# Decoder step: windowed attention, state-space branch, routed experts, final norm

A Trainium2 kernel in raw Bass, and a series of changes to it. Each change is traced through the code, then its result is given.

The kernel runs a decoder step over 256 prompt tokens and 32 sample tokens, held as three row tiles. The sync engine loads data, the tensor engine projects, transposes and multiplies into the eight banks of `ps`, and the scalar and vector engines evacuate the results, which they and the gpsimd engine transform. After attention, the state-space branch and the router, `run_experts` walks 32 expert places in blocks of 32 tokens, with weight pieces in 20 rotating slots. Banks 0 to 4 carry the residual, the second bias and the expert sums until the final norm. Order between engines comes from hand-placed semaphore counts, with `link` joining dependent instructions within one engine.

## The inputs

The reference program's inputs, by name, type and shape:

~~~text
x_prompt: float32 [1, 256, 1024]
x_sample: float32 [8, 4, 1024]
cache_k: float32 [1, 8, 1024, 8, 64]
cache_v: float32 [1, 8, 1024, 8, 64]
state_ssm_re: float32 [1, 8, 32, 64]
state_ssm_im: float32 [1, 8, 32, 64]
norm_mix_g: float32 [1, 1024]
w_in: float32 [1, 1024, 2048]
attn_out_norm_g: float32 [1, 512]
ssm_a_re: float32 [1, 32, 64]
ssm_a_im: float32 [1, 32, 64]
ssm_log_dt: float32 [1, 32]
ssm_b_re: float32 [1, 32, 64, 16]
ssm_b_im: float32 [1, 32, 64, 16]
ssm_c_re: float32 [1, 32, 16, 64]
ssm_c_im: float32 [1, 32, 16, 64]
ssm_d: float32 [1, 32, 16]
w_glu: float32 [1, 512, 512]
b_glu: float32 [1, 512]
ssm_out_norm_g: float32 [1, 512]
w_out: float32 [1, 1024, 1024]
norm_ffn_g: float32 [1, 1024]
w_router: float32 [1, 1024, 32]
b_router: float32 [1, 32]
w_moe1: float32 [1, 32, 1024, 2048]
b_moe1: float32 [1, 32, 2048]
w_moe2: float32 [1, 32, 1024, 1024]
b_moe2: float32 [1, 32, 1024]
norm_final_g: float32 [1024]
~~~

## The kernel

This version passes the check below. Parts that the changes do not touch are left out, as marked.

~~~python
from contextlib import ExitStack
import numpy as np
import concourse.bass as bass
from concourse import mybir
F32 = mybir.dt.float32
I32 = mybir.dt.int32
U32 = mybir.dt.uint32
ALU = mybir.AluOpType
ACT = mybir.ActivationFunctionType
AX = mybir.AxisListType.X
P = 128
D = 1024
J = D // P
SEQ, NB, NSEQ = 256, 8, 4
NS = NB * NSEQ
NTOK = SEQ + NS
TILES = [(0, P), (P, P), (SEQ, NS)]
SERVED = [2, 0, 1]
H, HD = 8, 64
SCALE = HD ** -0.5
PAST = 1024
NEXP, TOPK, DFF = 32, 4, 1024
CAP = 32
NQ = D // (P // CAP)
CHUNKS = -(-NTOK // CAP)
NI = 16
HALF = SEQ // 2
EPS = 1e-5
ALPHA, LIMIT = 1.702, 7.0
NEG = -1e30
TWO_PI = 6.283185307179586
TP_HI = 6.28125
TP_LO = TWO_PI - TP_HI
ROUND = 1.5 * 2.0 ** 23
PI_IN = 3.1415925
G_A = 0.7978845608028654 * 2.0
G_B = 0.044715
NPIECE = 12
NSLOT = 20
TURNS = 5
C_ID, C_GM, C_TRI, C_BP, C_BS, C_IOTA, C_QM = 0, 128, 256, 384, 768, 1600, 1984
C_STACK = 2048
C_TIE, C_PLACE, C_COL = 2080, 2112, 2144
C_ALL = 2146
APART = C_ALL - C_BP
FIXED = 2
def window_bias(delta):
    n = (((delta >= 0) & (delta <= 128)).astype(int)
         + ((delta >= 0) & (delta <= 512) & (delta % 4 == 0))
         + ((delta >= 0) & (delta <= 2048) & (delta % 16 == 0)))
    return np.where(n > 0, np.log(np.maximum(n, 1)), NEG)
def constants():
    c = np.zeros((P, C_ALL), np.float32)
    p = np.arange(P)[:, None]
    f = np.arange(P)[None, :]
    c[:, C_ID:C_ID + P] = p == f
    c[:, C_TRI:C_TRI + P] = p < f
    c[:, C_BP:C_BP + P] = window_bias(p - f)
    c[:, C_BP + P:C_BP + 3 * P] = window_bias(P + p - np.arange(SEQ)[None, :])
    qpos = PAST + p % NSEQ
    r = np.arange(P)
    for rt in range(4):
        c[:, C_BS + rt * P:C_BS + (rt + 1) * P] = window_bias(qpos - (512 + 4 * r + rt)[None, :])
    for half in range(2):
        at = C_BS + 512 + 160 * half
        c[:, at:at + P] = window_bias(qpos - (16 * (r % 32) + r // 32)[None, :])
        s = np.arange(NS)[None, :]
        same = (half * 4 + p // 8 % 4) == s // NSEQ
        c[:, at + P:at + 160] = np.where(same, window_bias(qpos - (PAST + s % NSEQ)), NEG)
    c[:, C_IOTA:C_IOTA + 384] = np.arange(384)
    c[:, C_GM:C_GM + P] = (f // 16) % 2 == p // 64
    k = np.arange(NB * 8)[None, :]
    c[:, C_QM:C_QM + NB * 8] = (k % 8 // 2 == k // 8 % 4) & (k % 2 == p // 64)
    c[:, C_STACK:C_STACK + NEXP] = p % NEXP == np.arange(NEXP)
    e = np.arange(NEXP)
    tie = np.where(e < FIXED, 1e5 * (FIXED - e), NEXP - 1 - e)
    c[:, C_TIE:C_TIE + NEXP] = tie
    c[0:NEXP, C_COL], c[0:NEXP, C_COL + 1] = tie, e
    c[:, C_PLACE:C_PLACE + NEXP] = places()
    return c
def places():
    spread = sorted(range(NEXP - FIXED), key=lambda i: int(format(i + 1, "05b")[::-1], 2))
    rank = list(range(NEXP))
    for r, i in enumerate(spread):
        rank[FIXED + i] = FIXED + r
    return np.array(rank)
def decoder_step(nc, I, O):
    with ExitStack() as ctx:
        def sb(name, shape, dt=F32):
            return ctx.enter_context(nc.sbuf_tensor(name, shape, dt))
        def sem(name):
            return ctx.enter_context(nc.semaphore(name))
# ... lines 93 to 105 left out
        def low_buf(n):
            low_at[0] += n
            return low[:, low_at[0] - n:low_at[0]]
        ident = con[:, C_ID:C_ID + P]
        tri = con[:, C_TRI:C_TRI + P]
        iota = con[:, C_IOTA:C_IOTA + 384]
# ... lines 112 to 124 left out
        def moe_buf(n):
            at[0] += n
            return uni[:, at[0] - n:at[0]]
# ... lines 128 to 167 left out
        PA_LR, PA_LI, PA_RD, PA_TH, PA_R, PA_C, PA_S, PA_AR, PA_AI, PA_FR, PA_FI = range(11)
        s5 = ring[:, 4:6, :].rearrange("p s n -> p (s n)")
        s5_at = [0]
        def s5_buf(n):
            s5_at[0] += n
            return s5[:, s5_at[0] - n:s5_at[0]]
# ... lines 174 to 216 left out
        ps = ctx.enter_context(nc.psum_tensor("ps", [P, 8, 512], F32))
# ... lines 218 to 225 left out
        S = {n: sem("s_" + n) for n in names}
        s_w = [sem(f"s_w{k}") for k in range(NSLOT)]
        NPRM = 11
        def bc(ap, shape):
            return ap.broadcast_to(shape)
        def keys_to(n):
            rt = n % 5
            return kT4[:, :, P * rt:P * rt + P] if rt < 4 else kT1[:, :, 0:P]
        block = ctx.enter_context(nc.Block())
        def slot(turn, k):
            return slots[(NPIECE * turn + k) % NSLOT]
        def landed(turn, k):
            return s_w[(NPIECE * turn + k) % NSLOT]
        def loads(turn, k):
            return 16 * ((NPIECE * turn + k) // NSLOT + 1)
        def piece(e, k):
            if k < 8:
                src = I["w_moe1"][0, bass.ds(e, 1), :, :].rearrange("a (q c m) (g n) -> (a c) q m g n", q=4, m=2, g=2)
                return src[:, k // 2, k % 2]
            src = I["w_moe2"][0, bass.ds(e, 1), :, :].rearrange("a (q c m) n -> (a c) q m n", q=4, m=2)
            return src[:, k - 8]
        def expert_at(eng, place):
            return eng.value_load(names_o[0:1, bass.ds(place, 1)], min_val=0, max_val=NEXP - 1)
        def run_experts(eng, block_of, named=False):
            done = eng.alloc_register()
            eng.reg_mov(done, 0)
            def expert(turn, e, before):
                count = eng.value_load(cnt[0:1, bass.ds(e, 1)], min_val=1, max_val=NTOK)
                name = expert_at(eng, e) if named else None
                with eng.Fori(0, 2 * CAP, CAP) as p:
                    with eng.If(count > p):
                        with eng.Fori(p, 2 * p + CAP, CAP) as o:
                            with eng.If(count > 2 * o - p):
                                with eng.Fori(2 * o - p, 6 * o - 4 * p + CAP, CAP) as c:
                                    with eng.If(count > c):
                                        n = eng.snap(done, min_val=0, max_val=NEXP * CHUNKS)
                                        first = nc.s_assert_within(c, 0, CHUNKS * CAP - CAP, skip_runtime_bounds_check_because="p, o, c of the three loops give 0; 1, 2; 3 to 8 times CAP")
                                        block_of(n, turn, name, before, first)
                                        eng.reg_add(done, done, 1)
            with nc.Fori(0, NEXP // TURNS, engines=[eng.engine], hint_back_edge=eng is nc.tensor) as g:
                for turn in range(TURNS):
                    expert(turn, g * TURNS + turn, g * (16 * TURNS * NPIECE // NSLOT))
            for turn in range(NEXP % TURNS):
                expert(turn, NEXP // TURNS * TURNS + turn, 16 * (NEXP // TURNS * TURNS * NPIECE // NSLOT))
            return eng.snap(done, min_val=NEXP, max_val=NEXP * CHUNKS)
        @block.sync
        def _(sp):
            sp.dma_start(x[:, 0:2, :], I["x_prompt"][0].rearrange("(t p) d -> p t d", p=P)).then_inc(S["x"], 16)
            sp.dma_start(x[0:NS, 2, :], I["x_sample"].rearrange("b t d -> (b t) d")).then_inc(S["x"], 16)
            sp.dma_start(con[:, 0:2 * P], I["con"][:, 0:2 * P]).then_inc(S["con"], 16)
            def small(dst, src):
                sp.dma_start(dst, src).then_inc(S["prm"], 16)
            def late(dst, src):
                sp.dma_start(dst, src).then_inc(S["late"], 16)
            wv = I["w_in"][0].rearrange("(p j) (g n) -> p g j n", j=J, g=4)
            with nc.allow_non_contiguous_dma(reason="parameters of a few hundred words"):
                sp.dma_start(gmx, I["norm_mix_g"][0].rearrange("(p j) -> p j", j=J)).then_inc(S["gmx"], 16)
                small(ld[0:NI, 0:2], I["ssm_log_dt"][0].rearrange("(i g) -> i g", g=2))
                small(par[0:NI, 0:P], I["ssm_a_re"][0].rearrange("(i g) n -> i (g n)", g=2))
                small(par[0:NI, P:2 * P], I["ssm_a_im"][0].rearrange("(i g) n -> i (g n)", g=2))
# ... lines 286 to 303 left out
            def load_cache(name, dst, b, sm):
                c = I[name][0, b].rearrange("r h e -> r (h e)")
                sp.dma_start(dst[:, 0:2048], c[512:1024].rearrange("(p j) n -> p (j n)", j=4)).then_inc(sm, 16)
                lo = c[0:512].rearrange("(i s) n -> s i n", s=16)
                for s in range(4):
                    sp.dma_start(dst[32 * s:32 * s + 32, 2048:2560], lo[s]).then_inc(sm, 16)
            def load_keys(b):
                if b >= 2:
                    sp.wait_ge(S["kt_ps"], 5 * (b - 1))
                load_cache("cache_k", k_cache[:, b % 2, :], b, S[f"kload{b % 2}"])
            def load_values(b):
                load_cache("cache_v", v_cache[:, b % 4, :], b, S[f"vload{b % 4}"])
# ... lines 316 to 334 left out
            for a, nm in enumerate("kv"):
                sp.dma_start(O[nm + "_p"].rearrange("a b (t p) h e -> p (a b t) (h e)", p=P), kv_rows[:, a, 0:2, :]).then_inc(S["out"], 16)
                sp.dma_start(O[nm + "_s"].rearrange("a b t h e -> (a b t) (h e)"), kv_rows[0:NS, a, 2, :]).then_inc(S["out"], 16)
            sp.wait_ge(S["sto"], 1)
            for r, nm in enumerate(("re_p", "im_p")):
# ... lines 340 to 344 left out
            def fill(n):
                turn, k = divmod(n, NPIECE)
                sp.dma_start(slots[n], piece(turn, k)).then_inc(landed(turn, k), 16)
# ... lines 348 to 367 left out
            fill(19)
            sp.wait_ge(S["comb"], 3)
            g_final = I["norm_final_g"].rearrange("(a d) -> a d", a=1)
            sp.dma_start(g_last, g_final.broadcast_to([P, D])).then_inc(S["gff"], 16)
            for q in range(4):
                sp.dma_start(g_quarter[32 * q:32 * q + 32, :], g_final[:, NQ * q:NQ * q + NQ].broadcast_to([NS, NQ])).then_inc(S["gff"], 16)
            def refill(turn, following, k, ahead):
                if k < NPIECE - 1:
                    sp.wait_ge(S["w_used"], ahead * (NPIECE - 1) + (k + 1))
                else:
                    sp.wait_ge(S["out_ps"], ahead + 1)
                later, k2 = divmod(k + NSLOT, NPIECE)
                sp.dma_start(slot(turn, k), piece(following[later - 1], k2)).then_inc(landed(turn, k), 16)
            whole, rest = divmod(NEXP * NPIECE - NSLOT, NPIECE)
            def blocks_ahead(e):
                return sp.value_load(blk_n[0:1, bass.ds(e, 1)], min_val=0, max_val=NEXP * CHUNKS)
# ... lines 384 to 401 left out
            for q in range(4):
                sp.dma_start(O["y_s"].rearrange("b t d -> (b t) d")[:, NQ * q:NQ * q + NQ], y_quarter[32 * q:32 * q + 32, :]).then_inc(S["out"], 16)
            sp.wait_ge(S["out"], 16 * 14)
        @block.gpsimd
        def _(pool):
            chain = [0]
            def link(ins):
                chain[0] += 1
                ins.then_inc(S["chain_p"], 1)
                pool.wait_ge(S["chain_p"], chain[0])
# ... lines 412 to 438 left out
            def tq(n):
                return smp[:, n, :].rearrange("p (i b) -> p i b", i=NI)
# ... lines 441 to 488 left out
            pool.memset(posm, -1.0)
            pool.memset(gate, 0.0).then_inc(S["swc"], 1)
            pool.memset(xs, 0.0).then_inc(S["zero"], 1)
        @block.scalar
        def _(act):
            chain = [0]
            A = act.activation
# ... lines 496 to 502 left out
            def features_out(j):
                act.wait_ge(S["xT_ps"], j + 1)
                A(accT[:, j, :], ps[:, 4 + j % 4, 0:NTOK], ACT.Copy, scale=gmx[:, j:j + 1]).then_inc(S["xT_a"], 1)
            act.wait_ge(S["prm"], 16 * NPRM)
            A(ld[0:NI, 0:2], ld[0:NI, 0:2], ACT.Exp).then_inc(S["dt"], 1)
# ... lines 508 to 526 left out
            act.wait_ge(S["proj_ev"], 16)
            A(kT1[:, :, P:P + NS], qkvu[:, 4:8, SEQ:], ACT.Copy).then_inc(S["kown"], 1)
            for n in range(6):
                a, t = divmod(n, 3)
# ... lines 531 to 533 left out
            def key_tile(n):
                act.wait_ge(S["kt_ps"], n + 1)
                if n >= 5:
                    act.wait_ge(S["sc"], n // 5)
                A(keys_to(n), ps[:, 4 + n % 2, :].rearrange("p (c n) -> p c n", c=4), ACT.Copy).then_inc(S["ktA"], 1)
            def keys_out(b):
                for n in range(5 * b, 5 * b + 5):
                    if b < 4 or n % 2 == 0:
                        key_tile(n)
            def sample_exp(half):
                act.wait_ge(S["nms"], half + 1)
                A(p_s[half], s_s, ACT.Exp, bias=st[:, 73:74], accum_out=st[:, 74:75]).then_inc(S["exs"], 1)
            def prompt_exp(hh):
                b = hh % 2
                act.wait_ge(S["nm"], hh + 1)
                A(prb[:, b, 0:P], scb[:, b, 0:P], ACT.Exp, bias=st[:, 12 + 2 * b:13 + 2 * b], accum_out=st[:, 16 + 2 * b:17 + 2 * b])
                A(prb[:, b, P:], scb[:, b, P:], ACT.Exp, bias=st[:, 13 + 2 * b:14 + 2 * b], accum_out=st[:, 17 + 2 * b:18 + 2 * b]).then_inc(S["ex"], 1)
            def prompt_out(hh):
                act.wait_ge(S["pt_ps"], hh + 1)
                A(ptb[:, hh % 2, :], ps[:, 6 + hh % 2, 0:3 * P], ACT.Copy).then_inc(S["pt"], 1)
            def probs_out(half):
                act.wait_ge(S["pts_ps"], half + 1)
                A(p_T[:, 0:512], ps[:, 0, :], ACT.Copy)
                A(p_T[:, 512:640], ps[:, 1, 0:P], ACT.Copy)
                A(p_T[0:NS, 640:768], ps[0:NS, 1, P:2 * P], ACT.Copy).then_inc(S["pts"], 1)
            def rows_of(half):
                act.wait_ge(S["pv"], half + 1)
                A(o_s[half], ps[:, 2, :], ACT.Copy).then_inc(S["o_ev"], 1)
# ... lines 562 to 598 left out
            def pairs(bank):
                return ps[:, bank, :].rearrange("p (a n) -> p a n", a=2)
            def early_out(jj):
                act.wait_ge(S["hT_ps"], jj + 1)
                A(accT[:, 2 * jj:2 * jj + 2, 0:P], pairs(jj)[:, :, 0:P], ACT.Copy)
                A(accT[:, 2 * jj:2 * jj + 2, SEQ:], pairs(jj)[:, :, P:P + NS], ACT.Copy).then_inc(S["xT_a"], 1)
            for k, t in enumerate(SERVED):
                n = TILES[t][1]
# ... lines 607 to 616 left out
            act.wait_ge(S["hT_ps"], 5)
            A(accT[:, 0:4, P:2 * P], ps[:, 4, :].rearrange("p (a n) -> p a n", a=4), ACT.Copy).then_inc(S["xT_a"], 1)
            act.wait_ge(S["hT_ps"], 6)
            act.wait_ge(S["hs3"], 1)
# ... lines 621 to 623 left out
            act.wait_ge(S["rout"], 1)
            A(rt_s[:, :, 2, :], rt_s[:, :, 2, :], ACT.Exp).then_inc(S["gex"], 1)
            act.wait_ge(S["gT_ps"], 1)
            A(gT[0:2 * NEXP, :], ps[0:2 * NEXP, 6, 0:P], ACT.Copy)
            A(gT[2 * NEXP:, 0:NS], ps[2 * NEXP:3 * NEXP, 6, 0:NS], ACT.Copy).then_inc(S["gT"], 1)
            def act_pass(n, turn, e, before, first):
                act.wait_ge(S["glin"], n + 1)
                A(sig, glu_b, ACT.Sigmoid, scale=ALPHA).then_inc(S["sgm"], 1)
                act.wait_ge(S["selT_ps"], n + 1)
                A(selT, ps[:, 5, 0:3 * P], ACT.Copy).then_inc(S["selT"], 1)
                act.wait_ge(S["out_ps"], n + 1)
                A(y, ps[:, 7, 0:NQ], ACT.Copy).then_inc(S["y"], 1)
            act.wait_ge(S["cntr"], 1)
            total = run_experts(act, act_pass)
            act.wait_ge(S["comb"], 3 + 1)
            A(sig, ps[:, 4, 0:NQ], ACT.Square, accum_out=st[:, 62:63]).then_inc(S["ss"], 1)
            act.wait_ge(S["comb"], 3 + 3)
            for t in range(2):
                ins = A(h[:, t, :].rearrange("p (q n) -> p q n", q=4), ps[:, 0:4, NQ * t:NQ * t + NQ], ACT.Square, accum_out=st[:, 60 + t:61 + t])
            ins.then_inc(S["ss"], 1)
            act.wait_ge(S["ms"], 3)
            A(st[:, 63:66], st[:, 63:66], ACT.Sqrt).then_inc(S["rt"], 1)
        @block.vector
        def _(dve):
            chain = [0]
            def link(ins):
                chain[0] += 1
                ins.then_inc(S["chain_v"], 1)
                dve.wait_ge(S["chain_v"], chain[0])
            tt, ts, stt = dve.tensor_tensor, dve.tensor_scalar, dve.scalar_tensor_tensor
            dve.memset(ones[:, :], 1.0)
            dve.memset(xb[:, :, :], 0.0)
            dve.memset(st[:, :], 1.0).then_inc(S["init"], 1)
            dve.wait_ge(S["ss"], 1)
# ... lines 658 to 669 left out
            def features_out(j):
                dve.wait_ge(S["xT_ps"], j + 1)
                ts(accT[:, j, :], ps[:, 4 + j % 4, 0:NTOK], gmx[:, j:j + 1], None, ALU.mult).then_inc(S["xT_d"], 1)
# ... lines 673 to 692 left out
            tt(cT[:, 0, :].rearrange("p (b n) -> p b n", b=4), ps[:, 2, :].rearrange("p (b n) -> p b n", b=4), gm4, ALU.mult)
            stt(cT[:, 1, :].rearrange("p (b n) -> p b n", b=4), ps[:, 3, :].rearrange("p (b n) -> p b n", b=4), -1.0, gm4, ALU.mult, ALU.mult).then_inc(S["xn"], 1)
            dve.wait_ge(S["exps"], 1)
            q = lambda n: prm[:, n, :]
# ... lines 697 to 744 left out
            for i in range(NI):
# ... lines 746 to 773 left out
                if i % 4 == 1 and i >= 4:
                    blk = i // 4 - 1
                    dve.wait_ge(S["yps"], 4 * (blk + 1))
                    stt(yS[:, blk, 0:SEQ], qkvu[:, 12 + blk, 0:SEQ], dsk[:, blk:blk + 1], ps[:, 2 + blk % 2, 0:SEQ], ALU.mult, ALU.add).then_inc(S["yS_ready"], 1)
            dve.wait_ge(S["yps"], NI)
            stt(yS[:, 3, 0:SEQ], qkvu[:, 15, 0:SEQ], dsk[:, 3:4], ps[:, 3, 0:SEQ], ALU.mult, ALU.add).then_inc(S["yS_ready"], 1)
            def pair_out(hp):
                dve.wait_ge(S["o_ps"], 2 * hp + 2)
                dve.tensor_copy(aT[:, hp, 0:SEQ], ps[:, 3, 0:SEQ]).then_inc(S["aT"], 1)
            def prompt_maxima(hh):
                b = hh % 2
                dve.wait_ge(S["s_ps"], hh + 1)
                link(stt(scb[:, b, :], ps[:, 6 + b, 0:3 * P], SCALE, con[:, C_BP:C_BP + 3 * P], ALU.mult, ALU.add))
                dve.tensor_reduce(st[:, 10:11], scb[:, b, 0:P], AX, ALU.max)
                link(dve.tensor_reduce(st[:, 11:12], scb[:, b, P:], AX, ALU.max))
                ts(st[:, 12 + 2 * b:14 + 2 * b], st[:, 10:12], -1.0, None, ALU.mult).then_inc(S["nm"], 1)
            def prompt_normalise(hh):
                b = hh % 2
                dve.wait_ge(S["ex"], hh + 1)
                link(dve.reciprocal(st[:, 20 + 2 * b:22 + 2 * b], st[:, 16 + 2 * b:18 + 2 * b]))
                ts(prb[:, b, 0:P], prb[:, b, 0:P], st[:, 20 + 2 * b:21 + 2 * b], None, ALU.mult)
                ts(prb[:, b, P:], prb[:, b, P:], st[:, 21 + 2 * b:22 + 2 * b], None, ALU.mult).then_inc(S["pn"], 1)
            def sample_maxima(half):
                dve.wait_ge(S["sc"], 4 * half + 4)
                if half:
                    dve.wait_ge(S["exs"], 1)
                stt(s_s[:, 0:512], ps[:, 0, :], SCALE, con[:, C_BS:C_BS + 512], ALU.mult, ALU.add)
                at = C_BS + 512 + 160 * half
                link(stt(s_s[:, 512:672], ps[:, 1, 0:160], SCALE, con[:, at:at + 160], ALU.mult, ALU.add))
                link(dve.tensor_reduce(st[:, 72:73], s_s, AX, ALU.max))
                ts(st[:, 73:74], st[:, 72:73], -1.0, None, ALU.mult).then_inc(S["nms"], 1)
            def sample_normalise(half):
                dve.wait_ge(S["exs"], half + 1)
                link(dve.reciprocal(st[:, 75:76], st[:, 74:75]))
                ts(p_s[half], p_s[half], st[:, 75:76], None, ALU.mult).then_inc(S["pns"], 1)
            def key_tile(n):
                dve.wait_ge(S["kt_ps"], n + 1)
                dve.wait_ge(S["sc"], n // 5)
                dve.tensor_copy(keys_to(n), ps[:, 4 + n % 2, :].rearrange("p (c n) -> p c n", c=4)).then_inc(S["ktD"], 1)
# ... lines 813 to 862 left out
            for b in range(4):
                dve.wait_ge(S["glu"], b + 1)
                link(tt(sqs[:, b, :], yS[:, b, :], kvb[:, b, :], ALU.mult))
                stt(kvb[:, b, :], yS[:, b, :], gss[:, b:b + 1], kvb[:, b, :], ALU.mult, ALU.mult).then_inc(S["mix"], 1)
            link(tt(sqs, sqs, sqs, ALU.mult))
            dve.tensor_reduce(sums[:, 1, :], sqs.rearrange("p b t -> p t b"), AX, ALU.add).then_inc(S["sq"], 1)
# ... lines 869 to 874 left out
            for k, t in enumerate(SERVED):
# ... lines 876 to 886 left out
                else:
                    b0 = 4 * t
                    xv = x[0:n, t, :].rearrange("p (a n) -> p a n", a=2)
                    link(stt(xv, ps[0:n, b0:b0 + 2, :], st[0:n, 42 + 2 * t:43 + 2 * t], xv, ALU.mult, ALU.add))
                    stt(xv, ps[0:n, b0 + 2:b0 + 4, :], st[0:n, 43 + 2 * t:44 + 2 * t], xv, ALU.mult, ALU.add).then_inc(S["x2"], 1)
                if k == 0:
                    dve.wait_ge(S["gff"], 16)
# ... lines 894 to 907 left out
            dve.wait_ge(S["lg"], 1)
            lg, masks, es = rt_s[:, :, 0, :], rt_s[:, :, 1, :], rt_s[:, :, 2, :]
            for t, (_, n) in enumerate(TILES):
                ins = stt(lg[0:n, t, :], ps[0:n, 6, 32 * t:32 * t + 32], st[0:n, 54 + t:55 + t], bro[0:n, :], ALU.mult, ALU.add)
            link(ins)
            for t, (_, n) in enumerate(TILES):
# ... lines 914 to 918 left out
            link(dve.tensor_copy(top[:, :, 16:20], tidx[:, :, 0:4]))
            tt(es, lg, bc(top[:, :, 0:1], [P, 3, NEXP]), ALU.subtract).then_inc(S["rout"], 1)
            o1 = oh
            link(tt(o1, bc(iota[:, 0:NEXP].unsqueeze(1).unsqueeze(1), [P, 3, TOPK, NEXP]), bc(top[:, :, 16:20].unsqueeze(3), [P, 3, TOPK, NEXP]), ALU.is_equal))
            dve.tensor_reduce(masks, o1.rearrange("p t k e -> p t e k"), AX, ALU.add).then_inc(S["mask"], 1)
            dve.wait_ge(S["mask"], 1)
            dve.wait_ge(S["gex"], 1)
            link(tt(es, es, masks, ALU.mult))
            link(dve.tensor_reduce(top[:, :, 24:25], es, AX, ALU.add))
            link(dve.reciprocal(top[:, :, 25:26], top[:, :, 24:25]))
            tt(es, es, bc(top[:, :, 25:26], [P, 3, NEXP]), ALU.mult).then_inc(S["gates"], 1)
            dve.wait_ge(S["gates"], 1)
            def by_expert(table, u, n):
                return table[0:n, :, u].rearrange("p e t -> p t e")
            for u, n in ((slice(0, 2), P), (slice(2, 3), NS)):
                dve.tensor_copy(by_expert(gate, u, n), es[0:n, u, :])
            dve.wait_ge(S["posps"], 1)
            link(stt(rt_s[:, :, 3, :], ps[:, 7, 0:96].rearrange("p (t e) -> p t e", t=3), 1.0, masks, ALU.add, ALU.mult))
            for u, n in ((slice(0, 2), P), (slice(2, 3), NS)):
                ts(by_expert(posm, u, n), rt_s[0:n, u, 3, :], -1.0, None, ALU.add)
            stt(put[:, 0, :], ps[0:NEXP, 7, 96:128], float(NEXP), tie_row, ALU.mult, ALU.add)
            link(stt(rank[:, 0:1], ps[0:NEXP, 7, 128:129], float(NEXP), tie_col, ALU.mult, ALU.add))
            link(ts(put[:, 1, :], put[:, 0, :], rank[:, 0:1], None, ALU.is_gt))
            link(dve.tensor_reduce(rank[:, 1:2], put[:, 1, :], AX, ALU.add))
            link(ts(put[:, 1, :], place_row, rank[:, 1:2], None, ALU.is_equal))
            ts(put[:, 2, :], put[:, 1, :], name_col, None, ALU.mult)
            ts(put[:, 3, :], put[:, 1, :], ps[0:NEXP, 7, 128:129], None, ALU.mult).then_inc(S["gates"], 1)
            dve.wait_ge(S["gT_ps"], 2)
            dve.tensor_copy(names_o[:, :], ps[:, 7, 192:224])
            ts(cnt[:, :], ps[:, 7, 224:256], 1.0, None, ALU.max).then_inc(S["cntr"], 1)
            link(ts(nblk[:, 0, :], ps[:, 7, 224:256], 1.0, (CAP - 1) / 2, ALU.max, ALU.add))
            link(ts(nblk[:, 0, :], nblk[:, 0, :], 1.0 / CAP, ROUND, ALU.mult, ALU.add))
            link(ts(nblk[:, 0, :], nblk[:, 0, :], -ROUND, None, ALU.add))
            link(dve.tensor_tensor_scan(nblk[:, 1, :], ones[:, 0:NEXP], nblk[:, 0, :], 0.0, ALU.mult, ALU.add))
            ts(blk_n[:, :], nblk[:, 1, :], -1.0, None, ALU.add).then_inc(S["blks"], 1)
            for table in (gate, posm):
                for q in range(1, 4):
                    ins = dve.tensor_copy(table[32 * q:32 * q + 32, :, 2], table[0:NS, :, 2])
            link(ins)
            def gating(n):
                dve.wait_ge(S["hid"], n)
                ts(glu_b, ps[:, 5, 0:NQ], LIMIT, None, ALU.min).then_inc(S["glin"], 1)
                ts(lin, ps[:, 5, NQ:2 * NQ], LIMIT, -LIMIT, ALU.min, ALU.max).then_inc(S["swc"], 1)
                dve.wait_ge(S["glin"], n)
                dve.wait_ge(S["swc"], n * 2)
                stt(lin, lin, 1.0, glu_b, ALU.add, ALU.mult).then_inc(S["swc"], 1)
                dve.wait_ge(S["swc"], n * 2 + 1)
                dve.wait_ge(S["sgm"], n)
                tt(mid, lin, sig, ALU.mult).then_inc(S["midr"], 1)
                dve.wait_ge(S["mt_ps"], n)
                dve.tensor_copy(mt, ps[:, 7, 0:NQ].rearrange("p (m c) -> p m c", c=P)).then_inc(S["mt"], 1)
            def dve_pass(n, turn, e, before, first):
                ib = bc(iota[:, bass.ds(first, CAP)].unsqueeze(1), [P, 3, CAP])
                pb = bc(posm[:, bass.ds(e, 1), :].rearrange("p e t -> p (e t)").unsqueeze(2), [P, 3, CAP])
                dve.wait_ge(S["selg"], n + 1)
                tt(sel, ib, pb, ALU.is_equal).then_inc(S["sel"], 1)
                with dve.If(n > 0):
                    gating(n)
                dve.tensor_copy(pick, bc(stack[:, bass.ds(e, 1)], [P, CAP])).then_inc(S["pick"], 1)
                dve.wait_ge(S["gath"], n + 1)
                dve.tensor_copy(xs, ps[:, 6, 0:NQ]).then_inc(S["xs"], 1)
                dve.wait_ge(S["xeT_ps"], n + 1)
                dve.tensor_copy(xe, ps[:, 6, NQ:2 * NQ].rearrange("p (m c) -> p m c", c=P)).then_inc(S["xe"], 1)
                dve.wait_ge(S["sel"], n + 1)
                gb = bc(gate[:, bass.ds(e, 1), :].rearrange("p e t -> p (e t)").unsqueeze(2), [P, 3, CAP])
                for q in range(P // CAP):
                    rows = slice(CAP * q, CAP * q + CAP)
# ... lines 986 to 1002 left out
            for t in range(2):
                by_quarter = lambda rows: rows.rearrange("p (q n) -> p q n", q=4)
                stt(by_quarter(x[:, t, :]), ps[:, 0:4, NQ * t:NQ * t + NQ], st[:, 66 + t:67 + t], by_quarter(g_last), ALU.mult, ALU.mult).then_inc(S["yfin"], 1)
            stt(y_quarter, ps[:, 4, 0:NQ], st[:, 68:69], g_quarter, ALU.mult, ALU.mult).then_inc(S["yfin"], 1)
        @block.tensor
        def _(pe):
# ... lines 1009 to 1011 left out
            def features(j):
                if j >= 4:
                    pe.wait_ge(S["xT_a"] if j % 2 else S["xT_d"], j // 2 - 1)
                for t, (t0, n) in enumerate(TILES):
                    ins = tp(ps[:, 4 + j % 4, t0:t0 + n], xn[0:n, t, j::J], ident[0:n, 0:n])
                ins.then_inc(S["xT_ps"], 1)
# ... lines 1018 to 1032 left out
            def project(n):
                c = blocks[n]
                if n == 0:
                    pe.wait_ge(S["win0"], 16)
                    pe.wait_ge(S["xT_a"], 4)
                    pe.wait_ge(S["xT_d"], 4)
                if n == 4:
# ... lines 1040 to 1056 left out
            def bu(i):
                rows = slice(32 * (i % 4), 32 * (i % 4) + 32)
                blk = i // 4
                if i >= 2:
                    pe.wait_ge(S["bu_used"], i - 1)
                for r in range(2):
                    ins = mm(ps[:, 6 + i % 2, SEQ * r:SEQ * r + SEQ], bT[rows, r, P * blk:P * blk + P], qkvu[rows, 12 + blk, 0:SEQ], start=True, stop=True)
                ins.then_inc(S["bu"], 1)
            def bu_samples():
                for i in range(NI):
                    rows, blk = slice(32 * (i % 4), 32 * (i % 4) + 32), i // 4
                    for r in range(2):
                        at = 64 * blk + NS * r
                        ins = mm(ps[:, i % 4, at:at + NS], bT[rows, r, P * blk:P * blk + P], qkvu[rows, 12 + blk, SEQ:], start=True, stop=True)
                ins.then_inc(S["bus_ps"], 1)
# ... lines 1072 to 1093 left out
            def keys_evicted(upto):
                by_act = min(upto, 20) + max(upto - 20 + 1, 0) // 2 if upto > 20 else upto
                if upto <= 20 or upto % 2:
                    pe.wait_ge(S["ktA"], by_act)
                else:
                    pe.wait_ge(S["ktD"], (upto - 20) // 2)
# ... lines 1100 to 1124 left out
            def probs(half):
                pe.wait_ge(S["pns"], half + 1)
                by_batch = ident.rearrange("p (h b n) -> p b h n", h=4, b=4)
                for rt in range(5):
                    mm(ps[:, rt // 4, P * (rt % 4):P * (rt % 4) + P], p_s[half][:, P * rt:P * rt + P], by_batch, start=True, stop=True)
                mm(ps[0:NS, 1, P:2 * P], p_s[half][:, 640:672], by_batch, start=True, stop=True).then_inc(S["pts_ps"], 1)
            def values(half):
                pe.wait_ge(S["pts"], half + 1)
# ... lines 1133 to 1164 left out
            def prompt_scores(hh):
                b, hp, rows = hh % 2, hh // 2, slice(64 * (hh % 2), 64 * (hh % 2) + 64)
                if hh >= 2:
                    pe.wait_ge(S["pt"], hh - 1)
                mm(ps[:, 6 + b, 0:P], qkvu[rows, hp, 0:P], qkvu[rows, 4 + hp, 0:P], start=True, stop=True)
                mm(ps[:, 6 + b, P:3 * P], qkvu[rows, hp, P:SEQ], qkvu[rows, 4 + hp, 0:SEQ], start=True, stop=True).then_inc(S["s_ps"], 1)
            def prompt_transposes(hh):
                b = hh % 2
                pe.wait_ge(S["pn"], hh + 1)
                tp(ps[:, 6 + b, 0:P], prb[:, b, 0:P], ident)
                tp(ps[:, 6 + b, P:2 * P], prb[:, b, P:2 * P], ident)
                tp(ps[:, 6 + b, 2 * P:3 * P], prb[:, b, 2 * P:3 * P], ident).then_inc(S["pt_ps"], 1)
            def prompt_values(hh):
                b, hp, rows = hh % 2, hh // 2, slice(64 * (hh % 2), 64 * (hh % 2) + 64)
                pe.wait_ge(S["pt"], hh + 1)
                if hh == 0:
                    pe.wait_ge(S["yS_ready"], 4)
                elif b == 0:
                    pe.wait_ge(S["aT"], hp)
                mm(ps[rows, 3, 0:SEQ], kv_rows[:, 1, 0, 64 * hh:64 * hh + 64], ptb[:, b, 0:SEQ], start=True, stop=False, skip_group_check=True)
                mm(ps[rows, 3, P:SEQ], kv_rows[:, 1, 1, 64 * hh:64 * hh + 64], ptb[:, b, SEQ:], start=False, stop=True, skip_group_check=True).then_inc(S["o_ps"], 1)
            pe.wait_ge(S["bu_used"], NI)
            prompt_scores(0)
# ... lines 1188 to 1223 left out
            def glu_block(ob):
                for kb in range(4):
                    ins = mm(ps[:, 4 + ob, 0:NTOK], w_glu[:, kb, P * ob:P * ob + P], yS[:, kb, :], start=(kb == 0), stop=(kb == 3))
                ins.then_inc(S["glu_ps"], 1)
# ... lines 1228 to 1248 left out
            def mixed_rows(t, a):
                t0, src = TILES[t][0], (aT, kvb)[a]
                for kb in range(4):
                    for c in range(2):
                        ins = mm(ps[:, 4 * t + 2 * a + c, :], src[:, kb, t0:t0 + P], w_out[:, 4 * a + kb, 512 * c:512 * c + 512],
                                 start=(kb == 0), stop=(kb == 3))
                return ins
            pe.wait_ge(S["sto"], 1)
            pe.wait_ge(S["aTs"], 4)
            mixed_rows(0, 0)
            pe.wait_ge(S["sq"], 1)
            for t, (t0, n) in enumerate(TILES):
                for a in range(2):
                    ins = mm(ps[0:n, 5, 2 * t + a:2 * t + a + 1], sums[:, a, t0:t0 + n], ones[:, 0:1], start=True, stop=True)
            ins.then_inc(S["ssq"], 1)
            mixed_rows(0, 1).then_inc(S["wo_ps"], 1)
# ... lines 1265 to 1268 left out
            mixed_rows(1, 0)
            mixed_rows(1, 1).then_inc(S["wo_ps"], 1)
            pe.wait_ge(S["h"], 2)
            pe.wait_ge(S["ss3"], 2)
            for j in range(J):
                at = 256 * (j % 2)
                tp(ps[:, j // 2, at:at + P], h[:, 0, j::J], ident)
                ins = tp(ps[:, j // 2, at + P:at + P + NS], h[0:NS, 2, j::J], ident[0:NS, 0:NS])
                if j % 2:
                    ins.then_inc(S["hT_ps"], 1)
            pe.wait_ge(S["h"], 3)
            for j in range(J):
                ins = tp(ps[:, 4 + j // 4, P * (j % 4):P * (j % 4) + P], h[:, 1, j::J], ident)
                if j % 4 == 3:
                    ins.then_inc(S["hT_ps"], 1)
            pe.wait_ge(S["xT_a"], 4 + 5)
            pe.wait_ge(S["xT_d"], 4 + 1)
            for k in range(2):
                for q in range(4):
                    j = 4 * k + q
                    ins = mm(ps[32 * q:32 * q + 32, 5, 0:NTOK], wr[:, j, :], accT[:, j, :], start=(k == 0), stop=(k == 1), skip_group_check=True)
            ins.then_inc(S["lgT"], 1)
            pe.wait_ge(S["lgs"], 1)
            for t, (t0, n) in enumerate(TILES):
                ins = mm(ps[0:n, 6, 32 * t:32 * t + 32], lgT[:, t0:t0 + n], stack, start=True, stop=True)
            ins.then_inc(S["lg"], 1)
            def residual(q):
                mm(ps[:, q, :].rearrange("p (t n) -> p t n", t=2), ident, x[:, 0:2, NQ * q:NQ * q + NQ], start=True, stop=True, skip_group_check=True)
                mm(ps[32 * q:32 * q + 32, 4, 0:NQ], ident[0:NS, 0:NS], x[0:NS, 2, NQ * q:NQ * q + NQ], start=True, stop=True, skip_group_check=True)
            residual(0)
            residual(1)
            pe.wait_ge(S["mask"], 1)
            for t, (t0, n) in enumerate(TILES):
                for u in range(t + 1):
                    m = TILES[u][1]
                    w = tri[0:m, 0:n] if u == t else ones[0:m, 0:n]
                    mm(ps[0:n, 7, 32 * t:32 * t + 32], w, rt_s[0:m, u, 1, :], start=(u == 0), stop=(u == t))
            for u in range(3):
                m = TILES[u][1]
                ins = mm(ps[:, 7, 96:128], ones[0:m, :], rt_s[0:m, u, 1, :], start=(u == 0), stop=(u == 2))
            for u in range(3):
                m = TILES[u][1]
                ins = mm(ps[0:NEXP, 7, 128:129], rt_s[0:m, u, 1, :], ones[0:m, 0:1], start=(u == 0), stop=(u == 2))
            ins.then_inc(S["posps"], 1)
            residual(2)
            residual(3)
            pe.wait_ge(S["gates"], 1)
            for t, (t0, n) in enumerate(TILES):
                ins = mm(ps[NEXP * t:NEXP * t + NEXP, 6, 0:n], rt_s[0:n, t, 2, :], ident[0:n, 0:n], start=True, stop=True)
            ins.then_inc(S["gT_ps"], 1)
            pe.wait_ge(S["gates"], 2)
            mm(ps[:, 7, 192:256], ones[0:NEXP, :], put[:, 2:4, :], start=True, stop=True).then_inc(S["gT_ps"], 1)
            pe.wait_ge(S["gT"], 1)
            pe.wait_ge(S["b2"], 16 * 7)
            for t in (0, 2, 1):
                e0, n = NEXP * t, TILES[t][1]
                if t == 1:
                    pe.wait_ge(S["comb"], 2)
                for q in range(4):
                    out = ps[:, q, NQ * t:NQ * t + NQ] if t < 2 else ps[32 * q:32 * q + 32, 4, 0:NQ]
                    ins = mm(out, gT[e0:e0 + NEXP, 0:n], b2_rows[e0:e0 + NEXP, NQ * q:NQ * q + NQ], start=False, stop=True, skip_group_check=True)
                ins.then_inc(S["comb"], 1)
            pe.wait_ge(S["cntr"], 1)
            def quarter(q):
                return slice(CAP * q, CAP * q + CAP)
            def sum_back(t):
                if t == 2:
                    return mm(ps[:, 4, 0:NQ], selT[:, 2 * P:], y, start=False, stop=True, skip_group_check=True)
                for q in range(4):
                    ins = mm(ps[:, q, NQ * t:NQ * t + NQ], selT[quarter(q), P * t:P * t + P], y[quarter(q), :], start=False, stop=True, skip_group_check=True)
                return ins
            def hidden(q):
                return ps[quarter(q), 5, :].rearrange("p (g n) -> p g n", g=2)
            def gather(n):
                pe.wait_ge(S["sel"], n + 1)
                for t in range(3):
                    for q in range(4):
                        ins = mm(ps[quarter(q), 6, 0:NQ], sel[:, t, :], h[:, t, NQ * q:NQ * q + NQ], start=(t == 0), stop=(t == 2), skip_group_check=True)
                ins.then_inc(S["gath"], 1)
            def gathered_columns(n):
                pe.wait_ge(S["pick"], n + 1)
                pe.wait_ge(S["selT"], n + 1)
                pe.wait_ge(S["xs"], n + 1)
                for m in range(2):
                    ins = tp(ps[:, 6, NQ + P * m:NQ + P * m + P], xs[:, m::2], ident)
                ins.then_inc(S["xeT_ps"], 1)
            def first_bias():
                for q in range(4):
                    mm(hidden(q), pick[quarter(q), :], b1_rows[quarter(q), :].rearrange("p (g n) -> p g n", g=2), start=True, stop=False, skip_group_check=True)
            def pe_pass(n, turn, e, before, first):
                def first_product(k):
                    pe.wait_ge(landed(turn, k), before + loads(turn, k))
                    for q in range(4):
                        ins = mm(hidden(q), xe[:, k % 2, quarter(k // 2)], slot(turn, k)[:, :, NQ * q:NQ * q + NQ], start=False, stop=(k == 7),
                                 skip_group_check=True)
                    return ins
                def second_product(k):
                    pe.wait_ge(landed(turn, k), before + loads(turn, k))
                    for m in range(2):
                        for q in range(4):
                            ins = mm(ps[quarter(q), 7, 0:NQ], mt[:, m, quarter(k - 8)], slot(turn, k)[:, m, NQ * q:NQ * q + NQ],
                                     start=(k == 8 and m == 0), stop=(k == 11 and m == 1), skip_group_check=True)
                    return ins
# ... lines 1372 to 1406 left out
            pe.wait_ge(S["selT"], total + 1)
            sum_back(2).then_inc(S["comb"], 1)
            sum_back(0).then_inc(S["comb"], 1)
            sum_back(1).then_inc(S["comb"], 1)
            pe.wait_ge(S["ss"], 2)
            for q in range(4):
                ins = mm(ps[quarter(q), 5, 0:1], stack, st[:, 62:63], start=True, stop=True)
            ins.then_inc(S["ssq"], 1)
_INS = """x_prompt x_sample cache_k cache_v state_ssm_re state_ssm_im norm_mix_g w_in attn_out_norm_g
    ssm_a_re ssm_a_im ssm_log_dt ssm_b_re ssm_b_im ssm_c_re ssm_c_im ssm_d w_glu b_glu ssm_out_norm_g
    w_out norm_ffn_g w_router b_router w_moe1 b_moe1 w_moe2 b_moe2 norm_final_g""".split()
_OUTS = [("y_p", (1, SEQ, D)), ("y_s", (NB, NSEQ, D)), ("k_p", (1, 1, SEQ, H, HD)), ("v_p", (1, 1, SEQ, H, HD)),
         ("re_p", (1, 1, 32, 64)), ("im_p", (1, 1, 32, 64)), ("k_s", (1, NB, NSEQ, H, HD)), ("v_s", (1, NB, NSEQ, H, HD)),
         ("re_s", (1, NB, 32, 64)), ("im_s", (1, NB, 32, 64))]
def kernel(**inputs):
# ... lines 1422 to 1427 left out
    for name in _INS + ["con"]:
        a = constants() if name == "con" else _np.ascontiguousarray(inputs[name])
        arrays[f"in_{name}_dram"] = a
        ins[name] = nc.dram_tensor(f"in_{name}_dram", a.shape, _mybir.dt.from_np(a.dtype), kind="ExternalInput").ap()
    for name, shape in _OUTS:
        outs[name] = nc.dram_tensor(f"out_{name}_dram", shape, _mybir.dt.float32, kind="ExternalOutput").ap()
# ... lines 1434 to 1437 left out
~~~

## The check

Each version is built for the chip and then run in the instruction-level simulator with its race detector on. The run must end, and the outputs must be finite and agree with the reference within bounds. A version can fail by a data race (a PSUM bank conflict among them), a semaphore race, a deadlock, NaN or inf, wrong values, a read of memory that it has not written, or a refusal by the build. The simulator fills memory that was never written with NaN and refuses most reads of bytes that still belong to an earlier tile.

## Change 1, to the kernel above

~~~diff
--- before.py
+++ after.py
@@ -637,8 +637,8 @@
             total = run_experts(act, act_pass)
             act.wait_ge(S["comb"], 3 + 1)
             A(sig, ps[:, 4, 0:NQ], ACT.Square, accum_out=st[:, 62:63]).then_inc(S["ss"], 1)
-            act.wait_ge(S["comb"], 3 + 3)
             for t in range(2):
+                act.wait_ge(S["comb"], 3 + 2 + t)
                 ins = A(h[:, t, :].rearrange("p (q n) -> p q n", q=4), ps[:, 0:4, NQ * t:NQ * t + NQ], ACT.Square, accum_out=st[:, 60 + t:61 + t])
             ins.then_inc(S["ss"], 1)
             act.wait_ge(S["ms"], 3)
~~~

The change splits the scalar engine's single wait on `comb` before the last two Square activations, so each tile `t` waits for its own count, `3 + 2 + t`. Two things are to be checked: whether each `comb` count is reached only after `sum_back(t)` for that tile has completed, and whether the read of `ps[:, 0:4, ...]` for tile 0 stays apart from the writes of `sum_back(1)` to the same banks.

Each of the three second-bias groups ends in `ins.then_inc(S["comb"], 1)`, so `comb` stands at 3 before the expert sums. The tensor engine then issues `sum_back(2)`, `sum_back(0)` and `sum_back(1)`, each with `.then_inc(S["comb"], 1)`, which gives 4, 5 and 6. The increment sits on the last matmul of its group, and matmuls complete in program order. Count 5 for `t = 0` and count 6 for `t = 1` therefore mean that the tile's own sums are complete.

With `t = 0` the Square reads columns 0 to 255 of banks 0 to 3 on all 128 partitions. `sum_back(1)` writes columns 256 to 511 of the same four banks, and no wait separates it from `sum_back(0)` in the tensor stream. Once `comb` shows 5, the scalar engine may read bank 0 while the first matmul of `sum_back(1)`, with `q = 0`, writes it.

The Trainium skill, "PSUM — Partial Sum Buffer", states that two engines on one bank and quadrant collide even at disjoint columns. Nothing orders this pair, so it is a race on bank 0.

Verdict: it fails with a data race.

Result: the version failed with a data race.

~~~text
PsumBankConflict: PSUM bank conflict (core 0): Activation READ(ps) and the earlier PE WRITE(ps) both use PSUM bank 0, partitions 0-31, and nothing orders them: the earlier instruction is PE instruction #5739 and engine Activation is only synchronized with PE instructions through #5738. Two engines may not access one 2048-byte PSUM bank within the same 32-partition quadrant at the same time, reads included and whether or not their bytes overlap (here partitions 0-127 on PE and 0-127 on Activation): the bank is one single-ported RAM per partition and the hardware does not arbitrate. On trn2 the NEFF runs to completion and NRT reports TRAINIUM_NC_ERROR_TYPE_PSUM_COLLISION (NRT_EXEC_COMPLETED_WITH_ERR, code 1004), a colliding read can return corrupted data and a colliding Activation or DVE write is mostly dropped; measured for every pairing of a PE write, an Activation read or write and a DVE read or write in one block, clean across quadrants and across banks. Order the two with a semaphore wait, or put them on different banks. (neuron-cc's scheduler fences such pairs, in a pass concourse does not run; Tile serializes the accesses to each PSUM bank.)
[cut]
~~~

## Change 2, to the kernel above

~~~diff
--- before.py
+++ after.py
@@ -1316,18 +1316,20 @@
             for t, (t0, n) in enumerate(TILES):
                 ins = mm(ps[NEXP * t:NEXP * t + NEXP, 6, 0:n], rt_s[0:n, t, 2, :], ident[0:n, 0:n], start=True, stop=True)
             ins.then_inc(S["gT_ps"], 1)
-            pe.wait_ge(S["gates"], 2)
-            mm(ps[:, 7, 192:256], ones[0:NEXP, :], put[:, 2:4, :], start=True, stop=True).then_inc(S["gT_ps"], 1)
             pe.wait_ge(S["gT"], 1)
             pe.wait_ge(S["b2"], 16 * 7)
-            for t in (0, 2, 1):
+            def second_bias(t):
                 e0, n = NEXP * t, TILES[t][1]
-                if t == 1:
-                    pe.wait_ge(S["comb"], 2)
                 for q in range(4):
                     out = ps[:, q, NQ * t:NQ * t + NQ] if t < 2 else ps[32 * q:32 * q + 32, 4, 0:NQ]
                     ins = mm(out, gT[e0:e0 + NEXP, 0:n], b2_rows[e0:e0 + NEXP, NQ * q:NQ * q + NQ], start=False, stop=True, skip_group_check=True)
                 ins.then_inc(S["comb"], 1)
+            second_bias(0)
+            pe.wait_ge(S["gates"], 2)
+            mm(ps[:, 7, 192:256], ones[0:NEXP, :], put[:, 2:4, :], start=True, stop=True).then_inc(S["gT_ps"], 1)
+            second_bias(2)
+            pe.wait_ge(S["comb"], 2)
+            second_bias(1)
             pe.wait_ge(S["cntr"], 1)
             def quarter(q):
                 return slice(CAP * q, CAP * q + CAP)
~~~

The change turns the second-bias loop into `second_bias(t)` and moves the `put` matmul, with its `gates` wait, between the calls for tiles 0 and 2. Two things are to be checked: whether the `gT` and `b2` waits can be met before the second `gT_ps` increment is issued, and whether `comb` reaches 2 only after the products of tiles 0 and 2 are complete.

The scalar engine fills `gT` after `act.wait_ge(S["gT_ps"], 1)`, and that first increment sits on the gate transposes, ahead of the `gT` wait in the tensor stream. `b2` counts the loads behind `b2_rows` and `b1_rows`; `b2_rows` is indexed by expert number `e0:e0 + NEXP`, and neither takes anything from `put`. Both waits can be met before the second `gT_ps` increment. The later `gates` wait needs the vector engine to reach `ts(put[:, 3, :], ...)`. That engine waits for `posps`, issued earlier, and reaches `dve.wait_ge(S["gT_ps"], 2)` only after raising `gates` to 2. No circle forms.

`second_bias(0)` raises `comb` to 1 on its last matmul, and `second_bias(2)` raises it to 2. The `put` matmul between them increments only `gT_ps`. Matmuls complete in program order, so `comb` at 2 stands for both groups, and `second_bias(1)` comes after that wait.

The moved matmul writes bank 7 with `start=True` and clears bits in that bank alone. Banks 0 to 4 keep the residual and its bits for the `start=False` products, whose operands and order are unchanged.

Verdict: it passes the check.

Result: the version passed the check.

## Change 3, on top of change 2

~~~diff
--- before.py
+++ after.py
@@ -932,6 +932,11 @@
                 return table[0:n, :, u].rearrange("p e t -> p t e")
             for u, n in ((slice(0, 2), P), (slice(2, 3), NS)):
                 dve.tensor_copy(by_expert(gate, u, n), es[0:n, u, :])
+            def in_all_quadrants(table):
+                for q in range(1, 4):
+                    ins = dve.tensor_copy(table[32 * q:32 * q + 32, :, 2], table[0:NS, :, 2])
+                return ins
+            in_all_quadrants(gate)
             dve.wait_ge(S["posps"], 1)
             link(stt(rt_s[:, :, 3, :], ps[:, 7, 0:96].rearrange("p (t e) -> p t e", t=3), 1.0, masks, ALU.add, ALU.mult))
             for u, n in ((slice(0, 2), P), (slice(2, 3), NS)):
@@ -943,6 +948,7 @@
             link(ts(put[:, 1, :], place_row, rank[:, 1:2], None, ALU.is_equal))
             ts(put[:, 2, :], put[:, 1, :], name_col, None, ALU.mult)
             ts(put[:, 3, :], put[:, 1, :], ps[0:NEXP, 7, 128:129], None, ALU.mult).then_inc(S["gates"], 1)
+            link(in_all_quadrants(posm))
             dve.wait_ge(S["gT_ps"], 2)
             dve.tensor_copy(names_o[:, :], ps[:, 7, 192:224])
             ts(cnt[:, :], ps[:, 7, 224:256], 1.0, None, ALU.max).then_inc(S["cntr"], 1)
@@ -951,10 +957,6 @@
             link(ts(nblk[:, 0, :], nblk[:, 0, :], -ROUND, None, ALU.add))
             link(dve.tensor_tensor_scan(nblk[:, 1, :], ones[:, 0:NEXP], nblk[:, 0, :], 0.0, ALU.mult, ALU.add))
             ts(blk_n[:, :], nblk[:, 1, :], -1.0, None, ALU.add).then_inc(S["blks"], 1)
-            for table in (gate, posm):
-                for q in range(1, 4):
-                    ins = dve.tensor_copy(table[32 * q:32 * q + 32, :, 2], table[0:NS, :, 2])
-            link(ins)
             def gating(n):
                 dve.wait_ge(S["hid"], n)
                 ts(glu_b, ps[:, 5, 0:NQ], LIMIT, None, ALU.min).then_inc(S["glin"], 1)
@@ -1281,6 +1283,10 @@
                 ins = tp(ps[:, 4 + j // 4, P * (j % 4):P * (j % 4) + P], h[:, 1, j::J], ident)
                 if j % 4 == 3:
                     ins.then_inc(S["hT_ps"], 1)
+            def residual(q):
+                mm(ps[:, q, :].rearrange("p (t n) -> p t n", t=2), ident, x[:, 0:2, NQ * q:NQ * q + NQ], start=True, stop=True, skip_group_check=True)
+            pe.wait_ge(S["xT_a"], 4 + 4)
+            residual(0)
             pe.wait_ge(S["xT_a"], 4 + 5)
             pe.wait_ge(S["xT_d"], 4 + 1)
             for k in range(2):
@@ -1288,15 +1294,15 @@
                     j = 4 * k + q
                     ins = mm(ps[32 * q:32 * q + 32, 5, 0:NTOK], wr[:, j, :], accT[:, j, :], start=(k == 0), stop=(k == 1), skip_group_check=True)
             ins.then_inc(S["lgT"], 1)
+            residual(1)
             pe.wait_ge(S["lgs"], 1)
             for t, (t0, n) in enumerate(TILES):
                 ins = mm(ps[0:n, 6, 32 * t:32 * t + 32], lgT[:, t0:t0 + n], stack, start=True, stop=True)
             ins.then_inc(S["lg"], 1)
-            def residual(q):
-                mm(ps[:, q, :].rearrange("p (t n) -> p t n", t=2), ident, x[:, 0:2, NQ * q:NQ * q + NQ], start=True, stop=True, skip_group_check=True)
+            residual(2)
+            residual(3)
+            for q in range(4):
                 mm(ps[32 * q:32 * q + 32, 4, 0:NQ], ident[0:NS, 0:NS], x[0:NS, 2, NQ * q:NQ * q + NQ], start=True, stop=True, skip_group_check=True)
-            residual(0)
-            residual(1)
             pe.wait_ge(S["mask"], 1)
             for t, (t0, n) in enumerate(TILES):
                 for u in range(t + 1):
@@ -1305,13 +1311,11 @@
                     mm(ps[0:n, 7, 32 * t:32 * t + 32], w, rt_s[0:m, u, 1, :], start=(u == 0), stop=(u == t))
             for u in range(3):
                 m = TILES[u][1]
-                ins = mm(ps[:, 7, 96:128], ones[0:m, :], rt_s[0:m, u, 1, :], start=(u == 0), stop=(u == 2))
+                ins = mm(ps[0:NEXP, 7, 96:128], ones[0:m, 0:NEXP], rt_s[0:m, u, 1, :], start=(u == 0), stop=(u == 2))
             for u in range(3):
                 m = TILES[u][1]
                 ins = mm(ps[0:NEXP, 7, 128:129], rt_s[0:m, u, 1, :], ones[0:m, 0:1], start=(u == 0), stop=(u == 2))
             ins.then_inc(S["posps"], 1)
-            residual(2)
-            residual(3)
             pe.wait_ge(S["gates"], 1)
             for t, (t0, n) in enumerate(TILES):
                 ins = mm(ps[NEXP * t:NEXP * t + NEXP, 6, 0:n], rt_s[0:n, t, 2, :], ident[0:n, 0:n], start=True, stop=True)
~~~

The change copies `gate` and `posm` to the other quadrants earlier, issues the `residual` matmuls sooner, and narrows the count matmul to `NEXP` partitions. Two things are to be checked: whether `residual(0)`, behind `xT_a` at `4 + 4`, writes bank 0 only after its last reader, and whether `in_all_quadrants(gate)` reads `gate[0:NS, :, 2]` only after the `by_expert` copy into it has completed.

Bank 0 is read by `early_out(0)`. `xT_a` is 4 after the features stage, each of the four `early_out` calls adds one, and the bank 4 copy is the fifth. At `4 + 4` the scalar engine, a FIFO queue, has finished reading bank 0, so `residual(0)` writes it safely.

`by_expert(gate, u, n)` with `slice(2, 3)` and `NS` writes `gate[0:NS, :, 2]`: 32 partitions, 32 elements at a step of 3. The next vector instruction is the `q = 1` copy of `in_all_quadrants(gate)`, which reads exactly `table[0:NS, :, 2]`. The last wait before the pair is `dve.wait_ge(S["gates"], 1)`, and it covers only instructions up to the scaling of `es`. The `by_expert` copy increments no semaphore, and no `link` stands between it and its reader.

The Trainium skill, "VectorE: DVE Perf Modes", states that the pipeline drain does not make a read after a write on that engine safe. The copy may therefore read stale gates, which is a data race on `gate`. The `posm` copies do follow `link` calls issued after their writes.

Verdict: it fails with a data race.

Result: the version failed with a data race.

~~~text
RaceCondition: Single-core race (core 0)
READ(uni) without proper synchronization with prior op WRITE(uni) which is DVE instruction #458, but this READ is only synchronized with DVE instructions through #456.
Prior Instruction I-2853 : DVE TensorCopy out=[dt.float32@uni_set+6370:[[9440, 32], [3, 32]]] in=[dt.float32@low_set+2594:[[3908, 32], [1, 32]]] 
Current Instruction I-2854 : DVE TensorCopy out=[dt.float32@uni_set+308450:[[9440, 32], [3, 32]]] in=[dt.float32@uni_set+6370:[[9440, 32], [3, 32]]] 
~~~

## Change 4, on top of change 2

~~~diff
--- before.py
+++ after.py
@@ -931,7 +931,13 @@
             def by_expert(table, u, n):
                 return table[0:n, :, u].rearrange("p e t -> p t e")
             for u, n in ((slice(0, 2), P), (slice(2, 3), NS)):
-                dve.tensor_copy(by_expert(gate, u, n), es[0:n, u, :])
+                ins = dve.tensor_copy(by_expert(gate, u, n), es[0:n, u, :])
+            def in_all_quadrants(table):
+                for q in range(1, 4):
+                    ins = dve.tensor_copy(table[32 * q:32 * q + 32, :, 2], table[0:NS, :, 2])
+                return ins
+            link(ins)
+            in_all_quadrants(gate)
             dve.wait_ge(S["posps"], 1)
             link(stt(rt_s[:, :, 3, :], ps[:, 7, 0:96].rearrange("p (t e) -> p t e", t=3), 1.0, masks, ALU.add, ALU.mult))
             for u, n in ((slice(0, 2), P), (slice(2, 3), NS)):
@@ -943,6 +949,7 @@
             link(ts(put[:, 1, :], place_row, rank[:, 1:2], None, ALU.is_equal))
             ts(put[:, 2, :], put[:, 1, :], name_col, None, ALU.mult)
             ts(put[:, 3, :], put[:, 1, :], ps[0:NEXP, 7, 128:129], None, ALU.mult).then_inc(S["gates"], 1)
+            link(in_all_quadrants(posm))
             dve.wait_ge(S["gT_ps"], 2)
             dve.tensor_copy(names_o[:, :], ps[:, 7, 192:224])
             ts(cnt[:, :], ps[:, 7, 224:256], 1.0, None, ALU.max).then_inc(S["cntr"], 1)
@@ -951,10 +958,6 @@
             link(ts(nblk[:, 0, :], nblk[:, 0, :], -ROUND, None, ALU.add))
             link(dve.tensor_tensor_scan(nblk[:, 1, :], ones[:, 0:NEXP], nblk[:, 0, :], 0.0, ALU.mult, ALU.add))
             ts(blk_n[:, :], nblk[:, 1, :], -1.0, None, ALU.add).then_inc(S["blks"], 1)
-            for table in (gate, posm):
-                for q in range(1, 4):
-                    ins = dve.tensor_copy(table[32 * q:32 * q + 32, :, 2], table[0:NS, :, 2])
-            link(ins)
             def gating(n):
                 dve.wait_ge(S["hid"], n)
                 ts(glu_b, ps[:, 5, 0:NQ], LIMIT, None, ALU.min).then_inc(S["glin"], 1)
@@ -1281,6 +1284,10 @@
                 ins = tp(ps[:, 4 + j // 4, P * (j % 4):P * (j % 4) + P], h[:, 1, j::J], ident)
                 if j % 4 == 3:
                     ins.then_inc(S["hT_ps"], 1)
+            def residual(q):
+                mm(ps[:, q, :].rearrange("p (t n) -> p t n", t=2), ident, x[:, 0:2, NQ * q:NQ * q + NQ], start=True, stop=True, skip_group_check=True)
+            pe.wait_ge(S["xT_a"], 4 + 4)
+            residual(0)
             pe.wait_ge(S["xT_a"], 4 + 5)
             pe.wait_ge(S["xT_d"], 4 + 1)
             for k in range(2):
@@ -1288,15 +1295,15 @@
                     j = 4 * k + q
                     ins = mm(ps[32 * q:32 * q + 32, 5, 0:NTOK], wr[:, j, :], accT[:, j, :], start=(k == 0), stop=(k == 1), skip_group_check=True)
             ins.then_inc(S["lgT"], 1)
+            residual(1)
             pe.wait_ge(S["lgs"], 1)
             for t, (t0, n) in enumerate(TILES):
                 ins = mm(ps[0:n, 6, 32 * t:32 * t + 32], lgT[:, t0:t0 + n], stack, start=True, stop=True)
             ins.then_inc(S["lg"], 1)
-            def residual(q):
-                mm(ps[:, q, :].rearrange("p (t n) -> p t n", t=2), ident, x[:, 0:2, NQ * q:NQ * q + NQ], start=True, stop=True, skip_group_check=True)
+            residual(2)
+            residual(3)
+            for q in range(4):
                 mm(ps[32 * q:32 * q + 32, 4, 0:NQ], ident[0:NS, 0:NS], x[0:NS, 2, NQ * q:NQ * q + NQ], start=True, stop=True, skip_group_check=True)
-            residual(0)
-            residual(1)
             pe.wait_ge(S["mask"], 1)
             for t, (t0, n) in enumerate(TILES):
                 for u in range(t + 1):
@@ -1305,13 +1312,11 @@
                     mm(ps[0:n, 7, 32 * t:32 * t + 32], w, rt_s[0:m, u, 1, :], start=(u == 0), stop=(u == t))
             for u in range(3):
                 m = TILES[u][1]
-                ins = mm(ps[:, 7, 96:128], ones[0:m, :], rt_s[0:m, u, 1, :], start=(u == 0), stop=(u == 2))
+                ins = mm(ps[0:NEXP, 7, 96:128], ones[0:m, 0:NEXP], rt_s[0:m, u, 1, :], start=(u == 0), stop=(u == 2))
             for u in range(3):
                 m = TILES[u][1]
                 ins = mm(ps[0:NEXP, 7, 128:129], rt_s[0:m, u, 1, :], ones[0:m, 0:1], start=(u == 0), stop=(u == 2))
             ins.then_inc(S["posps"], 1)
-            residual(2)
-            residual(3)
             pe.wait_ge(S["gates"], 1)
             for t, (t0, n) in enumerate(TILES):
                 ins = mm(ps[NEXP * t:NEXP * t + NEXP, 6, 0:n], rt_s[0:n, t, 2, :], ident[0:n, 0:n], start=True, stop=True)
~~~

The change copies `gate`, after a `link`, and `posm` to the other quadrants earlier, issues the `residual` matmuls sooner, and narrows the count matmul to `NEXP` partitions. Two things are to be checked: whether the writes to `gate[0:NS, :, 2]` and `posm[0:NS, :, 2]` have completed before `in_all_quadrants` reads them, and whether each moved `residual` writes its bank only after that bank's last reader.

The last `by_expert` copy for `gate` writes `gate[0:NS, :, 2]`, and `ins` now names it. `link(ins)` makes the vector engine wait for its completion before `in_all_quadrants(gate)` reads those rows. For `posm`, the two `ts` writes are followed by several `link` calls, the last on `ts(put[:, 1, :], place_row, ...)`. The vector queue is FIFO, so that wait covers both writes before `in_all_quadrants(posm)` starts. Its final copy is itself linked, ahead of any use in `dve_pass`.

Banks 0 to 3 were last read by `early_out(0)` to `early_out(3)`, which take `xT_a` from 4 to 8. `residual(0)` stands behind `4 + 4`, and the other three stand behind `4 + 5`. Bank 4's reader is the copy after `hT_ps` at 5, the fifth increment, so the sample-row loop is covered too. All these products precede the `start=False` bias products.

The narrowed count matmul writes `ps[0:NEXP, 7, 96:128]`, and the `stt` into `put[:, 0, :]` reads exactly those partitions. Its groups still run one after another.

Verdict: it passes the check.

Result: the version passed the check.

## Change 5, on top of change 4

~~~diff
--- before.py
+++ after.py
@@ -1321,20 +1321,18 @@
             for t, (t0, n) in enumerate(TILES):
                 ins = mm(ps[NEXP * t:NEXP * t + NEXP, 6, 0:n], rt_s[0:n, t, 2, :], ident[0:n, 0:n], start=True, stop=True)
             ins.then_inc(S["gT_ps"], 1)
+            pe.wait_ge(S["gates"], 2)
+            mm(ps[:, 7, 192:256], ones[0:NEXP, :], put[:, 2:4, :], start=True, stop=True).then_inc(S["gT_ps"], 1)
             pe.wait_ge(S["gT"], 1)
             pe.wait_ge(S["b2"], 16 * 7)
-            def second_bias(t):
+            for t in (0, 2, 1):
                 e0, n = NEXP * t, TILES[t][1]
+                if t == 1:
+                    pe.wait_ge(S["comb"], 2)
                 for q in range(4):
                     out = ps[:, q, NQ * t:NQ * t + NQ] if t < 2 else ps[32 * q:32 * q + 32, 4, 0:NQ]
                     ins = mm(out, gT[e0:e0 + NEXP, 0:n], b2_rows[e0:e0 + NEXP, NQ * q:NQ * q + NQ], start=False, stop=True, skip_group_check=True)
                 ins.then_inc(S["comb"], 1)
-            second_bias(0)
-            pe.wait_ge(S["gates"], 2)
-            mm(ps[:, 7, 192:256], ones[0:NEXP, :], put[:, 2:4, :], start=True, stop=True).then_inc(S["gT_ps"], 1)
-            second_bias(2)
-            pe.wait_ge(S["comb"], 2)
-            second_bias(1)
             pe.wait_ge(S["cntr"], 1)
             def quarter(q):
                 return slice(CAP * q, CAP * q + CAP)
~~~

The change puts the `put` matmul and its `gates` wait back ahead of the `gT` and `b2` waits, and replaces `second_bias` with a loop over tiles 0, 2, 1. Two things are to be checked: whether `gates` can reach 2 without any tensor-engine work that now follows the wait, and whether the wait for `comb` at 2 stands after the increments for tiles 0 and 2.

`gates` gets its first increment from the scaling of `es` and its second from `ts(put[:, 3, :], ...)`. On the way to the second, the vector engine waits for `mask`, which it raises itself, for `gex` from the scalar engine, for `posps`, and for its own `link` counts around the `gate` copies. The `posps` increment is on a matmul issued before the gate transposes. The scalar engine raises `gex` after `rout`, ahead of its wait for `gT_ps`. None of this needs `gT`, `b2` or a bias product, so the tensor engine passes the wait. The second `gates` increment also follows the vector engine's reads of bank 7, so the `put` matmul writes columns 192 to 255 of that bank safely.

The loop visits 0, 2, 1. Tile 0's last matmul raises `comb` to 1 and tile 2's raises it to 2; the test `if t == 1` then places the wait before tile 1's first matmul. Both increments are already issued, and matmuls complete in program order.

Tiles 0 and 1 both add into banks 0 to 3, where all four `residual` calls already left `x` with its bits set. The wait keeps these two groups apart.

Verdict: it passes the check.

Result: the version passed the check.

## Change 6, on top of change 4

~~~diff
--- before.py
+++ after.py
@@ -1295,7 +1295,6 @@
                     j = 4 * k + q
                     ins = mm(ps[32 * q:32 * q + 32, 5, 0:NTOK], wr[:, j, :], accT[:, j, :], start=(k == 0), stop=(k == 1), skip_group_check=True)
             ins.then_inc(S["lgT"], 1)
-            residual(1)
             pe.wait_ge(S["lgs"], 1)
             for t, (t0, n) in enumerate(TILES):
                 ins = mm(ps[0:n, 6, 32 * t:32 * t + 32], lgT[:, t0:t0 + n], stack, start=True, stop=True)
~~~

The change deletes the `residual(1)` call between the `lgT` increment and the `lgs` wait. Two things are to be checked: whether the matmuls into bank 6 still start only after `lgs` shows `lgT` to be ready, and whether bank 1 holds its quarter of `x`, with its written-bits set, when the second-bias matmuls accumulate onto it with `start=False`.

`pe.wait_ge(S["lgs"], 1)` still stands directly before the loop that writes `ps[0:n, 6, 32 * t:32 * t + 32]` from `lgT`. The deleted call wrote bank 1 and raised no semaphore, so bank 6 and its ordering are untouched.

In the version it starts from, the calls were `residual(0)`, `residual(1)`, `residual(2)` and `residual(3)`. Now `q = 1` is missing, and no other printed product brings `x[:, 0:2, 256:512]` into bank 1. The last matrix products there are the transposes `tp(ps[:, j // 2, ...` for `j = 2` and `3`, so the bank holds pieces of `h`. The second-bias and `sum_back` matmuls for tiles 0 and 1 use `start=False`. The Trainium skill, "PSUM — Partial Sum Buffer", says such a matmul adds where a written-bit is set and overwrites where it is clear. Neither case supplies the residual.

The final norm reads `ps[:, 0:4, ...]` for both its sum of squares and its output, so prompt rows of `y_p` come out wrong without any race. Sample rows lie in bank 4, filled by the separate `for q in range(4)` loop, and stay right.

Verdict: it gives wrong values.

Result: the version gave wrong values.

~~~text
output 0 (1, 256, 1024): relative error 4.094e-01 (under 2e-2 is asked for); farthest at (0, 196, 395): 102.89584350585938 for -50.05886459350586
output 1 (8, 4, 1024): relative error 4.709e-06 (under 2e-2 is asked for); farthest at (7, 1, 769): -11.47917366027832 for -11.478510856628418
output 2 (1, 1, 256, 8, 64): relative error 2.243e-06 (under 2e-2 is asked for); farthest at (0, 0, 136, 1, 42): 3.312124490737915 for 3.3121471405029297
output 3 (1, 1, 256, 8, 64): relative error 2.233e-06 (under 2e-2 is asked for); farthest at (0, 0, 85, 7, 55): 3.5551702976226807 for 3.555194854736328
output 4 (1, 1, 32, 64): relative error 1.500e-05 (under 2e-2 is asked for); farthest at (0, 0, 28, 36): -0.011617423966526985 for -0.011618237011134624
[cut]
~~~
